# Recurrent and convolution mixing block with gated feed-forward in split float32

A Trainium2 kernel in Tile, and a series of changes to it. Each change is traced through the code, then its result is given.

The kernel runs a residual block over two halves of 1024 columns: `in_phase` makes twelve recurrent or short-convolution units, `sweeps` projects them out, `up_phase` forms the gated feed-forward, and a second `sweeps` projects down. In every product of weights and activations each fp32 operand is split into a high and a low F32R part, and the parts are multiplied in three matmuls. The projections after `in_phase` use seven block products, and those of `sweeps` take their activations and weight sums from the DRAM blocks `y_d`, `f_d`, `so_d` and `sd_d`. SBUF pages come from tagged pools, among them 28 `act` slots and seven `tmp` slots, and accumulation is in eight PSUM banks. PE and the sync queue keep code order through `tc.manual_schedule`, while the other engines are scheduled by dependency. Stores are queued in `waiting` with a countdown, and each `tick`, made after a weight load or at the end of the kernel, issues those that are due on the sync queue.

## The inputs

The reference program's inputs, by name, type and shape:

~~~text
x: float32 [1, 2048, 1024]
norm1_g: float32 [1, 1024]
w_in: float32 [1, 1024, 3584]
lru_conv_w: float32 [1, 4, 1024]
lru_conv_b: float32 [1, 1024]
lru_wa: float32 [1, 16, 64, 64]
lru_ba: float32 [1, 1024]
lru_wx: float32 [1, 16, 64, 64]
lru_bx: float32 [1, 1024]
lru_lambda: float32 [1, 1024]
sc_conv_w: float32 [1, 3, 512]
w_out: float32 [1, 1536, 1024]
norm2_g: float32 [1, 1024]
w_up: float32 [1, 1024, 6144]
ffn_conv_w: float32 [1, 3, 6144]
w_down: float32 [1, 3072, 1024]
final_g: float32 [1024]
~~~

## The kernel

This version passes the check below.

~~~python
from contextlib import ExitStack
import concourse.bass as bass
import concourse.tile as tile
from concourse import mybir
from concourse._compat import with_exitstack
F32 = mybir.dt.float32
F32R = mybir.dt.float32r
AF = mybir.ActivationFunctionType
ALU = mybir.AluOpType
P = 128
D = 1024
S = 2048
KC = D // P
T = 1024
NB = 512
NH = S // T
NLRU = 8
NSC = 4
NFF = 24
UNITS = [(u[0], int(u[1])) for u in "L0 L1 S0 L2 L3 S1 L4 L5 S2 L6 L7 S3".split()]
EPS = 1e-6
HP = 120
HW = 90
WARM = 11
NOUT = NLRU + NSC
NI = NFF // 2
NO = NOUT // 2
W_OPS = ["W21", "W11", "W22", "W12"]
S_OPS = ["S1", "S2", "S3", "S4"]
F_OPS = ["B11", "B21", "B22", "T1", "T2", "T3", "T4"]
SWEEPS = [
    ("W11", "B11", True),
    ("S1", "T1", False),
    ("S2", "T2", True),
    ("W12", "B21", False),
    ("S3", "T3", True),
    ("S4", "B22", False),
    ("W22", "T4", True),
]
TAKEN = [
    [("11", 1, False)],
    [("12", 1, False), ("22", -1, False)],
    [("12", 1, False)],
    [("11", 1, True)],
    [("22", -1, True)],
    [("12", 1, True)],
    [("21", -1, True)],
]
PLACE = {"11": (0, 0), "12": (0, 1), "21": (1, 0), "22": (1, 1)}
O_G1, O_G2, O_GF = 0, 8, 16
O_LCW = 24
O_LCB = O_LCW + 32
O_BA = O_LCB + 8
O_BX = O_BA + 8
O_LAM = O_BX + 8
O_SCW = O_LAM + 8
O_FCW = O_SCW + 12
NPAR = O_FCW + 144
@with_exitstack
def block_kernel(
    ctx: ExitStack,
    tc: tile.TileContext,
    xT: bass.AP,
    w_in: bass.AP,
    w_gate: bass.AP,
    w_out: bass.AP,
    w_up: bass.AP,
    w_down: bass.AP,
    par: bass.AP,
    yT: bass.AP,
):
    nc = tc.nc
    ctx.enter_context(tc.manual_schedule(engines={mybir.EngineType.PE, mybir.EngineType.SP}))
    cp = ctx.enter_context(tc.tile_pool(name="cp", bufs=1))
    sb = ctx.enter_context(tc.tile_pool(name="sb", bufs=1))
    ub = ctx.enter_context(tc.tile_pool(name="ub", bufs=1))
    dr = ctx.enter_context(tc.tile_pool(name="dr", bufs=1, space=bass.MemoryType.DRAM))
    pp = ctx.enter_context(tc.tile_pool(name="pp", bufs=8, space=bass.MemoryType.PSUM))
    prm = cp.tile([P, NPAR], F32, name="prm")
    nc.sync.dma_start(prm, par)
    ones = cp.tile([P, P], F32, name="ones")
    nc.gpsimd.memset(ones, 1.0 / D)
    ones_r = cp.tile([P, P], F32R, name="ones_r")
    nc.scalar.activation(ones_r, ones, AF.Copy)
    eps = cp.tile([P, 1], F32, name="eps")
    nc.gpsimd.memset(eps, EPS)
    c8 = cp.tile([P, NLRU], F32, name="c8")
    nc8 = cp.tile([P, NLRU], F32, name="nc8")
    xl_halo = cp.tile([P, NLRU, 3], F32, name="xl_halo")
    h_last = cp.tile([P, NLRU], F32, name="h_last")
    p_halo = cp.tile([P, NSC, 2], F32, name="p_halo")
    u_halo = cp.tile([P, 2 * NFF, 2], F32, name="u_halo")
    def blocks(name, ops, n):
        return {o: [dr.tile([P, 2, NB], F32, name=f"{name}_{o}_{k}") for k in range(n // 2)] for o in ops}
    y_d = [blocks(f"y_d{h}", F_OPS, NO) for h in range(NH)]
    f_d = [blocks(f"f_d{h}", F_OPS, NI) for h in range(NH)]
    so_d = blocks("so_d", S_OPS, NO)
    sd_d = blocks("sd_d", S_OPS, NI)
    x2_d = [[dr.tile([2, P, T], F32, name=f"x2_d{h}_{m}") for m in range(KC // 2)] for h in range(NH)]
    x3_d = [dr.tile([2, P, T], F32, name=f"x3_d{m}") for m in range(KC // 2)]
    def col(o):
        return prm[:, o : o + 1]
    def page(name, tag, bufs):
        return sb.tile([P, 2, NB], F32, name=name, tag=tag, bufs=bufs)
    def act(name):
        return page(name, "act", 28)
    def wpage(name):
        return page(name, "w", 10)
    def tmp(name):
        return page(name, "tmp", 7)
    def big(name, side):
        return ub.tile([P, T + 3], F32, name=name, tag="ab"[side], bufs=2)
    def raw_tile(name):
        return sb.tile([P, 6, NB], F32, name=name, tag="wr", bufs=2)
    def pst(name):
        return pp.tile([P, NB], F32, name=name, tag="ps")
    def pst2(name):
        return [pst(f"{name}_b{b}") for b in range(T // NB)]
    def flat(t):
        return t.rearrange("p a b -> p (a b)")
    def r32(ap):
        return ap.bitcast(F32R)
    def blk(b):
        return slice(b * NB, (b + 1) * NB)
    def decay_rates():
        z = cp.tile([P, NLRU], F32, name="dz")
        t = cp.tile([P, NLRU], F32, name="dt")
        e = cp.tile([P, NLRU], F32, name="de")
        s2 = cp.tile([P, NLRU], F32, name="ds2")
        lam = prm[:, O_LAM : O_LAM + NLRU]
        nc.vector.tensor_scalar(z, lam, -1.0, None, ALU.mult)
        nc.vector.tensor_tensor(z, z, lam, ALU.max)
        nc.scalar.activation(t, z, AF.Tanh, scale=1.0 / 16.0)
        nc.vector.tensor_scalar(e, t, 1.0, None, ALU.add)
        nc.vector.reciprocal(e, e)
        nc.vector.tensor_scalar(t, t, -1.0, 1.0, ALU.mult, ALU.add)
        nc.vector.tensor_tensor(e, e, t, ALU.mult)
        for _ in range(3):
            nc.vector.tensor_tensor(e, e, e, ALU.mult)
        nc.vector.tensor_scalar(t, e, 2.0, None, ALU.add)
        nc.vector.reciprocal(t, t)
        nc.vector.tensor_tensor(t, t, e, ALU.mult)
        nc.vector.tensor_tensor(s2, t, t, ALU.mult)
        nc.vector.tensor_scalar(e, s2, 1.0 / 21.0, None, ALU.mult)
        for k in range(9, 0, -1):
            nc.vector.scalar_tensor_tensor(e, e, 1.0 / (2 * k + 1), s2, ALU.add, ALU.mult)
        nc.vector.scalar_tensor_tensor(e, e, 1.0, t, ALU.add, ALU.mult)
        nc.vector.tensor_scalar(t, lam, -1.0, 0.0, ALU.mult, ALU.max)
        nc.vector.scalar_tensor_tensor(t, e, 2.0, t, ALU.mult, ALU.add)
        nc.vector.tensor_scalar(c8, t, 8.0, None, ALU.mult)
        nc.vector.tensor_scalar(nc8, t, -8.0, None, ALU.mult)
    waiting = []
    def defer(n, dst, src):
        waiting.append([n, dst, src])
    def tick():
        for w in waiting:
            w[0] -= 1
        due = [w for w in waiting if w[0] <= 0]
        waiting[:] = [w for w in waiting if w[0] > 0]
        for _, dst, src in due:
            nc.sync.dma_start(dst, src)
    def split(hi, lo, src):
        nc.scalar.activation(r32(hi), src, AF.Copy)
        nc.vector.tensor_tensor(r32(lo), src, hi, ALU.subtract)
    def mm3(ps, w, x, first, last):
        (whi, wlo), (xhi, xlo) = w, x
        for i, (a, b) in enumerate(((whi, xhi), (whi, xlo), (wlo, xhi))):
            nc.tensor.matmul(ps, r32(a), r32(b), start=(first and i == 0), stop=(last and i == 2))
    gate_raw = {}
    def load_parts(src, name, parts, gate=None):
        tile_ = raw_tile(f"wr_{name}")
        raw = flat(tile_)
        hi = flat(wpage(f"wh_{name}"))
        lo = flat(wpage(f"wl_{name}"))
        n = T // parts
        for i in range(parts):
            ks = slice(i * n, (i + 1) * n)
            nc.sync.dma_start(raw[:, ks], src[:, ks])
            with tc.high_priority(offset=HW):
                split(hi[:, ks], lo[:, ks], raw[:, ks])
            if gate is not None and i == 0:
                gate_raw[gate] = tile_[:, 4, : 2 * P]
                nc.sync.dma_start(gate_raw[gate], w_gate[gate])
            yield hi, lo
    def load_weights(src, name, gate=None):
        out = next(load_parts(src, name, 1, gate))
        tick()
        return out
    def wcol(hl, k):
        s = slice(k * P, (k + 1) * P)
        return hl[0][:, s], hl[1][:, s]
    def product_step(ps, w, x, first, last):
        (whi, wlo), (xhi, xlo) = w, x
        for i, (a, b) in enumerate(((whi, xhi), (whi, xlo), (wlo, xhi))):
            for t in range(T // NB):
                nc.tensor.matmul(
                    ps[t], r32(a), r32(b[:, blk(t)]), start=(first and i == 0), stop=(last and i == 2)
                )
    def product(ps, wts, acts):
        n = len(acts)
        for k in range(n):
            product_step(ps, wcol(wts, k), acts[k], k == 0, k == n - 1)
    def add_square(acc, src, first, name, eng):
        if first:
            nc.scalar.activation(acc, src, AF.Square)
        else:
            sq = flat(tmp(f"sq_{name}"))[:, : src.shape[-1]]
            nc.scalar.activation(sq, src, AF.Square)
            eng.tensor_tensor(acc, acc, sq, ALU.add)
    def mean_split(acc, name):
        n = acc.shape[-1]
        hi = flat(tmp(f"rh_{name}"))[:, :n]
        lo = flat(tmp(f"rl_{name}"))[:, :n]
        with tc.high_priority(offset=HP):
            split(hi, lo, acc)
        return hi, lo
    def inv_rms(acc, name, parts=None):
        n = acc.shape[-1]
        terms = parts or mean_split(acc, name)
        pss = [pst(f"ms_{name}_{t}") for t in range(0, n, NB)]
        for i, x in enumerate(terms):
            for b, p in enumerate(pss):
                nc.tensor.matmul(p, ones_r, r32(x[:, blk(b)]), start=i == 0, stop=i == len(terms) - 1)
        with tc.high_priority(offset=HP):
            y = flat(tmp(f"ry_{name}"))[:, :n]
            for b, p in enumerate(pss):
                nc.scalar.activation(y[:, blk(b)], p, AF.Abs_reciprocal_sqrt, bias=eps)
                nc.vector.scalar_tensor_tensor(acc[:, blk(b)], p, EPS, y[:, blk(b)], ALU.add, ALU.mult)
            nc.vector.scalar_tensor_tensor(acc, acc, -0.5, y, ALU.mult, ALU.mult)
            nc.vector.scalar_tensor_tensor(acc, acc, 1.5, y, ALU.add, ALU.mult)
        return acc
    def with_halo(name, n, half, store, side):
        t = big(name, side)
        if half == 0:
            nc.gpsimd.memset(t[:, 0:n], 0.0)
        else:
            nc.gpsimd.tensor_copy(t[:, 0:n], store)
        return t
    def keep_halo(t, n, half, store):
        if half < NH - 1:
            nc.gpsimd.tensor_copy(store, t[:, T : T + n])
    def conv(dst, src, taps, o_w, bias=None):
        last = taps - 1
        if bias is None:
            nc.scalar.activation(dst, src[:, last : last + T], AF.Copy, scale=col(o_w + last))
        else:
            nc.scalar.activation(dst, src[:, last : last + T], AF.Identity, scale=col(o_w + last), bias=bias)
        for k in range(last - 1, -1, -1):
            nc.vector.scalar_tensor_tensor(dst, src[:, k : k + T], col(o_w + k), dst, ALU.mult, ALU.add)
    def lru_conv(c, half, ps, rs):
        xl = with_halo(f"xl{half}_{c}", 3, half, xl_halo[:, c, :], c % 2)
        evac(xl[:, 3 : 3 + T], ps, rs)
        keep_halo(xl, 3, half, xl_halo[:, c, :])
        cv = flat(act(f"cv{half}_{c}"))
        conv(cv, xl, 4, O_LCW + 4 * c, bias=col(O_LCB + c))
        xc = (flat(act(f"xch{half}_{c}")), flat(act(f"xcl{half}_{c}")))
        split(xc[0], xc[1], cv)
        return xc, cv
    def lru_gate(c, half, ps, rs):
        g = flat(act(f"g{half}_{c}"))
        evac(g, ps, rs)
        return g
    def gate_weights(c, half):
        raw = gate_raw[c]
        gw = flat(act(f"gw{half}_{c}"))
        hi, lo = gw[:, 0 : 2 * P], gw[:, 2 * P : 4 * P]
        with tc.high_priority(offset=HW):
            split(hi, lo, raw)
        return hi, lo
    def lru_gates(c, half, xc, gw):
        pss = []
        for g, name in enumerate("ri"):
            ps = pst2(f"z{name}{half}_{c}")
            product_step(ps, wcol(gw, g), xc, True, True)
            pss.append(ps)
        return pss
    def lru_scan(c, half, cv, g, ps_r, ps_i):
        n = f"{half}_{c}"
        r, i, a = (flat(act(f"{x}{n}")) for x in "ria")
        with tc.high_priority(offset=HP):
            for dst, ps, o in ((r, ps_r, O_BA), (i, ps_i, O_BX)):
                for b, p in enumerate(ps):
                    nc.scalar.activation(dst[:, blk(b)], p, AF.Sigmoid, bias=col(o + c))
        nc.vector.tensor_tensor(i, i, cv, ALU.mult)
        m = cv
        nc.scalar.activation(a, r, AF.Exp, scale=nc8[:, c : c + 1])
        nc.scalar.activation(m, r, AF.Tanh, scale=c8[:, c : c + 1])
        nc.scalar.activation(r, a, AF.Square)
        nc.vector.scalar_tensor_tensor(m, r, 1.0, m, ALU.add, ALU.mult)
        nc.scalar.activation(m, m, AF.Sqrt)
        nc.vector.tensor_tensor(i, i, m, ALU.mult)
        h = r
        init = 0.0 if half == 0 else h_last[:, c : c + 1]
        nc.vector.tensor_tensor_scan(h, a, i, init, ALU.mult, ALU.add)
        if half < NH - 1:
            nc.gpsimd.tensor_copy(h_last[:, c : c + 1], h[:, T - 1 : T])
        nc.scalar.activation(g, g, AF.Gelu_apprx_tanh)
        nc.vector.tensor_tensor(h, g, h, ALU.mult)
        return h
    def in_product(o, half, acts):
        ps = pst2(f"zin{half}_{o}")
        product(ps, load_weights(w_in[o], f"in{half}_{o}", o - NLRU if NLRU <= o < 2 * NLRU else None), acts)
        return ps
    def evac(dst, ps, rs):
        with tc.high_priority(offset=HP):
            for b, p in enumerate(ps):
                nc.vector.tensor_tensor(dst[:, blk(b)], p, rs[:, blk(b)], ALU.mult)
    def sc_first(s, half, acts, rs, ps):
        cc = flat(act(f"cc{half}_{s}"))
        evac(cc, ps, rs)
        ps = in_product(24 + s, half, acts)
        pr = with_halo(f"pr{half}_{s}", 2, half, p_halo[:, s, :], 0)
        evac(pr[:, 2 : 2 + T], ps, rs)
        nc.vector.tensor_tensor(pr[:, 2 : 2 + T], pr[:, 2 : 2 + T], cc, ALU.mult)
        keep_halo(pr, 2, half, p_halo[:, s, :])
        return pr
    def sc_second(s, half, acts, rs, pr):
        ps = in_product(16 + s, half, acts)
        sbt = flat(act(f"sb{half}_{s}"))
        evac(sbt, ps, rs)
        cv = flat(act(f"sv{half}_{s}"))
        conv(cv, pr, 3, O_SCW + 3 * s)
        nc.vector.tensor_tensor(cv, cv, sbt, ALU.mult)
        return cv
    def x_prep(half, k, parts=1):
        x = (flat(act(f"x{half}_{k}")) if half == 0 else big(f"x{half}_{k}", k % 2))[:, :T]
        hi = flat(act(f"xh{half}_{k}"))
        lo = flat(act(f"xl{half}_{k}"))
        g = col(O_G1 + k)
        n = T // parts
        for i in range(parts):
            ts = slice(i * n, (i + 1) * n)
            nc.sync.dma_start(x[:, ts], xT[k, :, half * T + i * n : half * T + (i + 1) * n])
            nc.scalar.activation(r32(hi[:, ts]), x[:, ts], AF.Copy, scale=g)
            nc.vector.scalar_tensor_tensor(r32(lo[:, ts]), x[:, ts], g, hi[:, ts], ALU.mult, ALU.subtract)
        return hi, lo, x
    def x_square(half, k, acc, x):
        add_square(acc, x, k == 0, f"a{half}_{k}", nc.vector)
    def first_product(unit):
        kind, c = unit
        return c if kind == "L" else 20 + c
    def in_phase(half, acts, acc, between):
        if half == 0:
            acts = []
            loads = [load_parts(w_in[o], f"in{half}_{o}", KC // 2, g) for o, g in ((0, None), (NLRU, 0))]
            wts = [None, None]
            pss = [pst2(f"zin{half}_{o}") for o in (0, NLRU)]
            xs = []
            for k in range(KC):
                for i, ld in enumerate(loads):
                    wts[i] = next(ld, wts[i])
                hi, lo, x = x_prep(half, k, 2 if k == 0 else 1)
                acts.append((hi, lo))
                xs.append(x)
                for ps, wt in zip(pss, wts):
                    product_step(ps, wcol(wt, k), acts[k], k == 0, k == KC - 1)
            for k in range(KC):
                x_square(half, k, acc, xs[k])
        else:
            pss = [in_product(o, half, acts) for o in (0, NLRU)]
        parts = mean_split(acc, f"a{half}")
        gw = gate_weights(0, half)
        ps_2 = in_product(1, half, acts) if half == 0 else None
        rs = inv_rms(acc, f"a{half}", parts)
        xc, cv = lru_conv(0, half, pss[0], rs)
        if half == 0:
            decay_rates()
        cur = (xc, cv, lru_gate(0, half, pss[1], rs))
        ps_n = None
        for n, (kind, c) in enumerate(UNITS):
            nxt = UNITS[n + 1] if n + 1 < len(UNITS) else None
            if kind == "L":
                if len(cur) < 3:
                    cur = (*cur, lru_gate(c, half, in_product(NLRU + c, half, acts), rs))
                xc, cv, g = cur
                ps_n = ps_2 or in_product(first_product(nxt), half, acts)
                ps_2 = None
                ps_g = in_product(NLRU + nxt[1], half, acts) if n == 0 else None
                if n > 0:
                    gw = gate_weights(c, half)
                gates = lru_gates(c, half, xc, gw)
                if nxt[0] == "L":
                    cur = lru_conv(nxt[1], half, ps_n, rs)
                    if ps_g is not None:
                        cur = (*cur, lru_gate(nxt[1], half, ps_g, rs))
                y = lru_scan(c, half, cv, g, *gates)
            else:
                pr = sc_first(c, half, acts, rs, ps_n)
                y = sc_second(c, half, acts, rs, pr)
                if nxt is not None:
                    ps_n = in_product(first_product(nxt), half, acts)
                    cur = lru_conv(nxt[1], half, ps_n, rs)
            if n % 2 == 0:
                put(y_d[half], 5 if n < NOUT - 2 else 4, n // 2, "B11", y[:, blk(0)])
                even = y
            else:
                c, d = flat(tmp(f"yc{half}_{n}")), flat(tmp(f"yd{half}_{n}"))
                combine(y_d[half], 5, n // 2, even, y, c, d)
            between(n)
    def put(dst, when, i, op, src):
        defer(when, dst[op][i // 2][:, i % 2, :], src)
    def combine(dst, when, i, a, b, c, d):
        t0, t1 = blk(0), blk(1)
        nc.vector.tensor_tensor(c[:, t0], a[:, t0], a[:, t1], ALU.subtract)
        nc.vector.tensor_tensor(d[:, t0], b[:, t1], a[:, t1], ALU.subtract)
        nc.vector.scalar_tensor_tensor(c[:, t1], c[:, t0], -1.0, b[:, t1], ALU.mult, ALU.subtract)
        nc.vector.scalar_tensor_tensor(d[:, t1], c[:, t1], -1.0, b[:, t0], ALU.mult, ALU.subtract)
        for op, src in zip(
            ("T1", "T2", "B21", "T3", "B22", "T4"), (c[:, t0], c[:, t1], b[:, t0], d[:, t0], b[:, t1], d[:, t1])
        ):
            put(dst, when, i, op, src)
    def add_squares(acc, t, i, r, name):
        a = acc[:, blk(t)]
        sq = tmp(f"sq_{name}_{t}_{i}")
        nc.scalar.activation(flat(sq), flat(r), AF.Square)
        if i == 0:
            nc.vector.tensor_tensor(a, sq[:, 0, :], sq[:, 1, :], ALU.add)
        else:
            nc.vector.tensor_tensor(a, a, sq[:, 0, :], ALU.add)
            nc.vector.tensor_tensor(a, a, sq[:, 1, :], ALU.add)
    def res_page(name, side):
        return ub.tile([P, 2, NB], F32, name=name, tag="ab"[side], bufs=2)
    def x_residual(half, alloc):
        def get(key, p):
            mh, t = PLACE[key]
            r = alloc(key, f"xr{half}_{key}_{p}")
            c = 4 * mh + 2 * p
            o = half * T + t * NB
            nc.sync.dma_start(r, xT[c : c + 2, :, o : o + NB].rearrange("m p c -> p m c"))
            return r
        return get
    def store_pair(dst, t, r, when=1):
        defer(when, dst[:, :, blk(t)].rearrange("m p c -> p m c"), r)
    def h_prep(half, k, rs):
        a = big(f"ha{half}_{k}", 0)[:, :T]
        b = big(f"hb{half}_{k}", 0)[:, :T]
        for t, kk in ((a, k), (b, k + 4)):
            nc.sync.dma_start(t, x2_d[half][kk // 2][kk % 2])
            nc.vector.scalar_tensor_tensor(t, t, col(O_G2 + kk), rs, ALU.mult, ALU.mult)
        c = flat(tmp(f"hc{half}_{k}"))
        q = flat(tmp(f"hq{half}_{k}"))[:, :NB]
        t0, t1 = blk(0), blk(1)
        nc.vector.tensor_tensor(c[:, t0], a[:, t0], a[:, t1], ALU.subtract)
        nc.vector.scalar_tensor_tensor(c[:, t1], c[:, t0], -1.0, b[:, t1], ALU.mult, ALU.subtract)
        nc.vector.tensor_tensor(a[:, t1], b[:, t1], a[:, t1], ALU.subtract)
        nc.vector.scalar_tensor_tensor(q, c[:, t1], -1.0, b[:, t0], ALU.mult, ALU.subtract)
        out = {}
        for t, names in ((a, ("B11", "T3")), (b, ("B21", "B22")), (c, ("T1", "T2"))):
            hi, lo = act(f"hh{names[0]}{half}_{k}"), act(f"hl{names[0]}{half}_{k}")
            split(flat(hi), flat(lo), t)
            for i, n in enumerate(names):
                out[n] = (hi[:, i, :], lo[:, i, :])
        t4 = act(f"ht{half}_{k}")
        split(t4[:, 0, :], t4[:, 1, :], q)
        out["T4"] = (t4[:, 0, :], t4[:, 1, :])
        return out
    def up_weights(half, j):
        n = f"up{half}_{j}"
        raw = raw_tile(f"wr_{n}")
        for dst, ch in ((raw[:, 1:4:2, :], j), (raw[:, 0:3:2, :], NFF + j)):
            nc.sync.dma_start(dst, w_up[ch].rearrange("p (h c) -> p h c", h=2))
        tick()
        def two(lo_i, hi_i, name):
            src = raw[:, lo_i : hi_i + 1 : hi_i - lo_i, :]
            hi, lo = wpage(f"wh{name}_{n}"), wpage(f"wl{name}_{n}")
            split(hi, lo, src)
            return [(hi[:, i, :], lo[:, i, :]) for i in range(2)]
        def add(o, a, b):
            nc.vector.tensor_tensor(raw[:, o, :], raw[:, a, :], raw[:, b, :], ALU.add)
        add(4, 2, 0)
        w11, s1 = two(1, 4, "a")
        add(5, 4, 1)
        w12, s2 = two(3, 5, "b")
        add(1, 1, 0)
        s3, w22 = two(1, 2, "c")
        add(0, 5, 3)
        d = wpage(f"whd_{n}")
        split(d[:, 0, :], d[:, 1, :], raw[:, 0, :])
        return {"W11": w11, "W12": w12, "W22": w22, "S1": s1, "S2": s2, "S3": s3, "S4": (d[:, 0, :], d[:, 1, :])}
    class Pair:
        def __init__(self, half, j, hs, wt):
            self.half, self.j, self.hs, self.wt = half, j, hs, wt
            self.x, self.a, self.c = None, None, None
        def run(self, ps, w, x, first, last):
            hi, lo = self.wt[w]
            for k in range(4):
                s = slice(k * P, (k + 1) * P)
                f, l = first and k == 0, last and k == 3
                for i, (p, o) in enumerate(((hi, 0), (hi, 1), (lo, 0))):
                    nc.tensor.matmul(
                        ps,
                        r32(p[:, s]),
                        r32(self.hs[k][x][o]),
                        start=f and i == 0,
                        stop=l and i == 2,
                        skip_group_check=True,
                    )
        def copy(self, dst):
            with tc.high_priority(offset=HP):
                nc.scalar.activation(dst, self.x, AF.Copy)
        def add(self, dst, ps):
            with tc.high_priority(offset=HP):
                nc.vector.tensor_tensor(dst, ps, dst, ALU.add)
        def begin(self):
            n = f"{self.half}_{self.j}"
            self.ug = with_halo(f"ug{n}", 2, self.half, u_halo[:, self.j, :], 0)
            self.un = with_halo(f"un{n}", 2, self.half, u_halo[:, NFF + self.j, :], 1)
            self.g = [self.ug[:, 2 + b * NB : 2 + (b + 1) * NB] for b in range(2)]
            self.n = [self.un[:, 2 + b * NB : 2 + (b + 1) * NB] for b in range(2)]
            self.x = pst(f"zx{n}")
            self.run(self.x, "W11", "B11", True, False)
            self.copy(self.g[0])
        def sum1(self):
            self.c = pst(f"zc{self.half}_{self.j}")
            self.run(self.c, "S1", "T1", True, False)
        def second(self):
            a = pst(f"za{self.half}_{self.j}")
            self.run(a, "W12", "B21", True, True)
            self.add(self.g[0], a)
        def middle(self, between):
            self.run(self.x, "S2", "T2", False, False)
            self.copy(self.g[1])
            between()
            self.run(self.x, "S3", "T3", False, False)
            self.copy(self.n[1])
            self.add(self.n[1], self.c)
        def fourth(self):
            self.run(self.x, "W22", "T4", False, True)
            self.copy(self.n[0])
            keep_halo(self.un, 2, self.half, u_halo[:, NFF + self.j, :])
        def end(self):
            self.run(self.c, "S4", "B22", False, True)
            self.add(self.g[1], self.c)
            keep_halo(self.ug, 2, self.half, u_halo[:, self.j, :])
    even = []
    def up_rest(half, j, ug, un):
        cg, cu = flat(tmp(f"cg{half}_{j}")), flat(tmp(f"cu{half}_{j}"))
        conv(cu, un, 3, O_FCW + 3 * (NFF + j))
        conv(cg, ug, 3, O_FCW + 3 * j)
        nc.scalar.activation(cg, cg, AF.Gelu_apprx_tanh)
        nc.vector.scalar_tensor_tensor(cu, cg, -1.0, cu, ALU.mult, ALU.mult)
        when = {NFF - 2: 3, NFF - 1: 6}.get(j, 1)
        if j % 2 == 0:
            put(f_d[half], when, j // 2, "B11", cu[:, blk(0)])
            even.append(cu)
        else:
            combine(f_d[half], when, j // 2, even.pop(), cu, cg, flat(tmp(f"tt{half}_{j}")))
    def up_phase(half, hs, between):
        wts = [up_weights(half, 0), up_weights(half, 1)]
        cur = Pair(half, 0, hs, wts[0])
        cur.begin()
        cur.sum1()
        for j in range(NFF):
            if j + 2 < NFF:
                wts.append(up_weights(half, j + 2))
            nxt = Pair(half, j + 1, hs, wts[j + 1]) if j + 1 < NFF else None
            if nxt is None:
                cur.middle(cur.sum1)
                cur.second()
                cur.fourth()
            else:
                cur.middle(cur.second)
                nxt.begin()
                cur.fourth()
                if j + 2 < NFF:
                    nxt.sum1()
            cur.end()
            up_rest(half, j, cur.ug, cur.un)
            cur = nxt
            between(j)
    SUMS = (("S1", "W21", "W22"), ("S3", "W21", "W11"), ("S2", "S1", "W11"), ("S4", "S2", "W12"))
    def sums_at(stages, also=None):
        def between(n):
            if also is not None:
                also(n)
            for k, src, dst, i2 in stages.get(n, ()):
                o, a, b = SUMS[k // 2]
                t = dst[o][i2]
                if k % 2 == 0:
                    old = src[W_OPS.index(a), i2] if a in W_OPS else flat(dst[a][i2])
                    nc.scalar.dma_start(flat(t), old)
                else:
                    nc.gpsimd.dma_start(flat(t), src[W_OPS.index(b), i2], accum_op=ALU.add, max_dma_last_dim=2 * T)
        return between
    def sweeps(half, wsrc, fsrc, ni, name, residual, done, beside, tail=0):
        keep = None
        res = {}
        step = 0
        for s, (wo, fo, on_x) in enumerate(SWEEPS):
            if s == 0:
                xs = [pst(f"{name}x{half}_{m}") for m in range(4)]
            ps = xs if on_x else [pst(f"{name}y{half}_{s}_{m}") for m in range(4)]
            first, last = s == 0 or not on_x, s == len(SWEEPS) - 1
            held = []
            def mm(ms, wt, ft, i, k):
                for m in ms:
                    c = slice(m * P, (m + 1) * P)
                    w = (wt[0][:, k, c], wt[1][:, k, c])
                    for n, (p, x) in enumerate(((w[0], ft[0]), (w[0], ft[1]), (w[1], ft[0]))):
                        nc.tensor.matmul(
                            ps[m],
                            r32(p),
                            r32(x[:, k, :]),
                            start=first and i == 0 and n == 0,
                            stop=(last or not on_x) and i == ni - 1 and n == 2,
                            skip_group_check=True,
                        )
            for i2 in range(ni // 2):
                raw = raw_tile(f"wr_{name}{half}_{s}_{i2}")
                nc.sync.dma_start(raw[:, 0:2, :], wsrc(wo, i2))
                nc.sync.dma_start(raw[:, 2:4, :], fsrc[fo][i2])
                tick()
                parts = []
                with tc.high_priority(offset=HW):
                    for o, n in ((0, "w"), (2, "f")):
                        hi, lo = wpage(f"{n}h_{name}{half}_{s}_{i2}"), wpage(f"{n}l_{name}{half}_{s}_{i2}")
                        split(hi, lo, raw[:, o : o + 2, :])
                        parts.append((hi, lo))
                if i2 == 1:
                    for key, _, _ in TAKEN[s]:
                        if key not in res:
                            res[key] = [residual(key, p) for p in range(2)]
                for k in range(2):
                    if last and 2 * i2 + k >= ni - tail:
                        held.append((*parts, 2 * i2 + k, k))
                    else:
                        mm(range(4), *parts, 2 * i2 + k, k)
                beside(step)
                step += 1
            for m in range(4):
                for h in held:
                    mm((m,), *h)
                for key, sign, final in TAKEN[s]:
                    r = res[key][m // 2][:, m % 2, :]
                    with tc.high_priority(offset=HP):
                        nc.vector.tensor_tensor(r, r, ps[m], ALU.add if sign > 0 else ALU.subtract)
                    if final:
                        done(key, m, res[key][m // 2])
    def nothing(_):
        pass
    warm = pst("warm")
    for i in range(WARM):
        nc.tensor.matmul(warm[:, :P], ones, ones, start=True, stop=True)
    def acc_tile(name):
        return flat(tmp(f"ss_{name}"))
    ss1 = [None, None]
    ss2 = [None, None]
    ss1[0] = acc_tile("a0")
    out_sums = {}
    for k in range(8):
        out_sums[k + 1] = [(k, w_out, so_d, i2) for i2 in range(NO // 2)]
    in_phase(0, None, ss1[0], sums_at(out_sums))
    x1 = []
    ss1[1] = acc_tile("a1")
    ss2[0] = acc_tile("b0")
    def x1_beside(s):
        if s % 2 == 0 and 2 <= s <= 2 * KC:
            hi, lo, x = x_prep(1, len(x1))
            x_square(1, len(x1), ss1[1], x)
            x1.append((hi, lo))
    def wsrc(w, sums):
        def get(o, i2):
            if o in W_OPS:
                return w[W_OPS.index(o), i2].rearrange("p (k c) -> p k c", k=2)
            return sums[o][i2]
        return get
    def store_done(dst, acc, name):
        def done(key, m, r):
            if m % 2 == 0:
                return
            mh, t = PLACE[key]
            store_pair(dst[2 * mh + m // 2], t, r, 2 if key == "21" else 4)
            add_squares(acc, t, 0 if key in ("11", "22") and m == 1 else 1, r, f"{name}{key}{m}")
        return done
    out_w = wsrc(w_out, so_d)
    sweeps(
        0,
        out_w,
        y_d[0],
        NO,
        "o",
        x_residual(0, lambda key, n: act(n)),
        store_done(x2_d[0], ss2[0], "b0"),
        x1_beside,
    )
    rs2 = [[], []]
    def late_mean(acc, name, out, first):
        held = []
        def between(n):
            if n == first:
                held.append(mean_split(acc, name))
            elif n == first + 1:
                out.append(inv_rms(acc, name, held[0]))
        return between
    in_phase(
        1,
        x1,
        ss1[1],
        sums_at({k + 3: [(k, w_down, sd_d, i2) for i2 in range(NI // 2)] for k in range(8)}, late_mean(ss2[0], "b0", rs2[0], 1)),
    )
    hs = [[], []]
    ss2[1] = acc_tile("b1")
    def h_beside(half, at):
        def beside(s):
            if s in at:
                hs[half].append(h_prep(half, len(hs[half]), rs2[half][0]))
        return beside
    def res_alloc(key, n):
        return res_page(n, 1) if key == "12" else tmp(n) if key == "21" else act(n)
    sweeps(
        1,
        out_w,
        y_d[1],
        NO,
        "o",
        x_residual(1, res_alloc),
        store_done(x2_d[1], ss2[1], "b1"),
        h_beside(0, (2, 6, 10, 15)),
    )
    up_phase(0, hs[0], late_mean(ss2[1], "b1", rs2[1], 1))
    ss3 = acc_tile("c0")
    down_w = wsrc(w_down, sd_d)
    def down_residual(half, alloc):
        def get(key, p):
            mh, t = PLACE[key]
            r = alloc(key, f"x2r{half}_{key}_{p}")
            nc.sync.dma_start(r, x2_d[half][2 * mh + p][:, :, blk(t)].rearrange("m p c -> p m c"))
            return r
        return get
    sweeps(
        0,
        down_w,
        f_d[0],
        NI,
        "d",
        down_residual(0, lambda key, n: res_page(n, "21 12".split().index(key)) if key in ("21", "12") else act(n)),
        store_done(x3_d, ss3, "c0"),
        h_beside(1, (4, 12, 25, 34)),
    )
    rs3 = []
    up_phase(1, hs[1], late_mean(ss3, "c0", rs3, 1))
    def scaled(ap, m, rs):
        nc.vector.scalar_tensor_tensor(ap, ap, col(O_GF + m), rs, ALU.mult, ALU.mult)
    accl = [flat(tmp(f"ss_l{t}"))[:, :NB] for t in range(2)]
    kept = {}
    terms = []
    def down1_beside(s):
        if s >= 4 and s % 4 == 0 and s // 4 <= KC // 2:
            i = s // 4 - 1
            for m in range(2):
                t = act(f"fx{i}_{m}")
                nc.sync.dma_start(flat(t), x3_d[i][m])
                scaled(flat(t), 2 * i + m, rs3[0])
                defer(1, yT[2 * i + m, :, 0:T], flat(t))
        if s == 6 * (NI // 2) + 1:
            finish_block(1, inv_rms(accl[1], "l1"))
    def finish_block(t, rs):
        for key in ("12", "22") if t else ("11", "21"):
            mh = PLACE[key][0]
            for p, r in enumerate(kept[key]):
                for m in range(2):
                    scaled(r[:, m, :], 4 * mh + 2 * p + m, rs)
                c = 4 * mh + 2 * p
                o = T + t * NB
                defer(4, yT[c : c + 2, :, o : o + NB].rearrange("m p c -> p m c"), r)
    def down1_done(key, m, r):
        t = PLACE[key][1]
        if m % 2 == 0:
            kept.setdefault(key, []).append(r)
        with tc.high_priority(offset=HP if key == "21" else 0):
            if key == "21" and m == 3:
                sq = flat(tmp("sq_last"))[:, :NB]
                nc.scalar.activation(sq, r[:, 1, :], AF.Square)
                terms.extend(mean_split(sq, "l2"))
                return
            add_square(accl[t], r[:, m % 2, :], key in ("11", "22") and m == 0, f"l{key}_{m}", nc.vector)
            if key == "21" and m == 2:
                terms.extend(mean_split(accl[0], "l0"))
    sweeps(1, down_w, f_d[1], NI, "d", down_residual(1, lambda key, n: act(n)), down1_done, down1_beside, tail=4)
    finish_block(0, inv_rms(accl[0], "l0", terms))
    while waiting:
        tick()
def _cols(a):
    import numpy as np
    a = np.asarray(a)
    return a.reshape(-1, P).T
def _taps(a):
    import numpy as np
    a = np.asarray(a)
    k, c = a.shape
    return a.reshape(k, c // P, P).transpose(2, 1, 0).reshape(P, -1)
def _blocks(w, n):
    import numpy as np
    w = w.reshape(n // 2, 2, 2, P, 2, NB)
    at = ((1, 0), (0, 0), (1, 1), (0, 1))
    return np.stack([w[:, :, kh, :, mh].transpose(0, 2, 1, 3).reshape(n // 2, P, T) for mh, kh in at])
def _arrange(i):
    import numpy as np
    f = {k: np.asarray(v) for k, v in i.items()}
    x = f["x"]
    out = {}
    out["xT"] = x[0].T.reshape(KC, P, S)
    out["w_in"] = f["w_in"][0].reshape(KC, P, 28, P).transpose(2, 1, 0, 3).reshape(28, P, D)
    wg = np.zeros((NLRU, P, 2, P), x.dtype)
    for g, name in enumerate(("lru_wa", "lru_wx")):
        w = f[name][0].reshape(NLRU, 2, 64, 64)
        wg[:, 0:64, g, 0:64] = w[:, 0]
        wg[:, 64:128, g, 64:128] = w[:, 1]
    out["w_gate"] = wg.reshape(NLRU, P, 2 * P)
    w = f["w_out"][0].reshape(NOUT, P, D)
    out["w_out"] = _blocks(w[[c if kind == "L" else NLRU + c for kind, c in UNITS]], NO)
    out["w_down"] = _blocks(f["w_down"][0], NI)
    out["w_up"] = f["w_up"][0].reshape(KC, P, 2 * NFF, P).transpose(2, 1, 0, 3).reshape(2 * NFF, P, D)
    out["par"] = np.concatenate(
        [
            _cols(f["norm1_g"][0]),
            _cols(f["norm2_g"][0]),
            _cols(f["final_g"]),
            _taps(f["lru_conv_w"][0]),
            _cols(f["lru_conv_b"][0]),
            _cols(f["lru_ba"][0]),
            _cols(f["lru_bx"][0]),
            _cols(f["lru_lambda"][0]),
            _taps(f["sc_conv_w"][0]),
            _taps(f["ffn_conv_w"][0]),
        ],
        axis=1,
    )
    return {k: np.ascontiguousarray(v) for k, v in out.items()}
_INS = ["xT", "w_in", "w_gate", "w_out", "w_up", "w_down", "par"]
def kernel(**inputs):
    import numpy as np
    import concourse.bacc as bacc
    from concourse.bass_utils import run_bass_kernel_spmd
    nc = bacc.Bacc("TRN2", target_bir_lowering=False, num_devices=1, dynamic_dma_scratch_size=1024)
    arranged = _arrange(inputs)
    arrays, args = {}, []
    for name in _INS:
        a = arranged[name]
        arrays[f"in_{name}"] = a
        args.append(nc.dram_tensor(f"in_{name}", a.shape, mybir.dt.from_np(a.dtype), kind="ExternalInput").ap())
    args.append(nc.dram_tensor("out_yT", (KC, P, S), F32, kind="ExternalOutput").ap())
    with tile.TileContext(nc) as tc:
        block_kernel(tc, *args)
    r = run_bass_kernel_spmd(nc, [arrays], core_ids=[0])
    y = r.results[0]["out_yT"]
    return np.ascontiguousarray(y.reshape(D, S).T).reshape(1, S, D)
~~~

## The check

Each version is built for the chip and then run in the instruction-level simulator with its race detector on. The run must end, and the outputs must be finite and agree with the reference within bounds. A version can fail by a data race (a PSUM bank conflict among them), a semaphore race, a deadlock, NaN or inf, wrong values, a read of memory that it has not written, or a refusal by the build. The simulator fills memory that was never written with NaN and refuses most reads of bytes that still belong to an earlier tile. Tile gives a tile its slot at its first write; tiles of one tag take their slots in the order in which the code first writes them, while other ready work may be reordered; a deadlock over slots is found when the kernel is built.

## Change 1, to the kernel above

~~~diff
--- before.py
+++ after.py
@@ -395,7 +395,7 @@
                 even = y
             else:
                 c, d = flat(tmp(f"yc{half}_{n}")), flat(tmp(f"yd{half}_{n}"))
-                combine(y_d[half], 5, n // 2, even, y, c, d)
+                combine(y_d[half], 4, n // 2, even, y, c, d)
             between(n)
     def put(dst, when, i, op, src):
         defer(when, dst[op][i // 2][:, i % 2, :], src)
@@ -568,19 +568,23 @@
             up_rest(half, j, cur.ug, cur.un)
             cur = nxt
             between(j)
-    SUMS = (("S1", "W21", "W22"), ("S3", "W21", "W11"), ("S2", "S1", "W11"), ("S4", "S2", "W12"))
-    def sums_at(stages, also=None):
+    def sums(src, dst, i):
+        a, b, c = tmp(f"sa{i}"), tmp(f"sb{i}"), tmp(f"sc{i}")
+        for o, t in zip(W_OPS, (a[:, 0, :], a[:, 1, :], b[:, 0, :], b[:, 1, :])):
+            nc.sync.dma_start(t, src[W_OPS.index(o), i // 2].rearrange("p (k c) -> p k c", k=2)[:, i % 2, :])
+        add = nc.vector.tensor_tensor
+        add(c[:, 0, :], a[:, 0, :], b[:, 0, :], ALU.add)
+        add(c[:, 1, :], c[:, 0, :], a[:, 1, :], ALU.add)
+        add(a[:, 0, :], a[:, 0, :], a[:, 1, :], ALU.add)
+        add(b[:, 1, :], c[:, 1, :], b[:, 1, :], ALU.add)
+        for o, t in zip(S_OPS, (c[:, 0, :], c[:, 1, :], a[:, 0, :], b[:, 1, :])):
+            put(dst, 2, i, o, t)
+    def sums_at(at, also=None):
         def between(n):
             if also is not None:
                 also(n)
-            for k, src, dst, i2 in stages.get(n, ()):
-                o, a, b = SUMS[k // 2]
-                t = dst[o][i2]
-                if k % 2 == 0:
-                    old = src[W_OPS.index(a), i2] if a in W_OPS else flat(dst[a][i2])
-                    nc.scalar.dma_start(flat(t), old)
-                else:
-                    nc.gpsimd.dma_start(flat(t), src[W_OPS.index(b), i2], accum_op=ALU.add, max_dma_last_dim=2 * T)
+            if n in at:
+                sums(*at[n])
         return between
     def sweeps(half, wsrc, fsrc, ni, name, residual, done, beside, tail=0):
         keep = None
@@ -646,10 +650,7 @@
     ss1 = [None, None]
     ss2 = [None, None]
     ss1[0] = acc_tile("a0")
-    out_sums = {}
-    for k in range(8):
-        out_sums[k + 1] = [(k, w_out, so_d, i2) for i2 in range(NO // 2)]
-    in_phase(0, None, ss1[0], sums_at(out_sums))
+    in_phase(0, None, ss1[0], sums_at({n: (w_out, so_d, n - 2) if n < 2 + NO else (w_down, sd_d, n - 2 - NO) for n in range(2, 11)}))
     x1 = []
     ss1[1] = acc_tile("a1")
     ss2[0] = acc_tile("b0")
@@ -696,7 +697,7 @@
         1,
         x1,
         ss1[1],
-        sums_at({k + 3: [(k, w_down, sd_d, i2) for i2 in range(NI // 2)] for k in range(8)}, late_mean(ss2[0], "b0", rs2[0], 1)),
+        sums_at({n: (w_down, sd_d, n + 1) for n in range(2, 11)}, late_mean(ss2[0], "b0", rs2[0], 1)),
     )
     hs = [[], []]
     ss2[1] = acc_tile("b1")
~~~

The change forms the `w_out` and `w_down` block sums in SBUF `tmp` pages, stores them to `so_d` and `sd_d` through `put`, and shortens the countdown in `combine` for `y_d`. Two things are to be checked: whether each sync load in `sums` finds a `tmp` slot whose releasing stores precede it on that queue, and whether the three pages hold `S1` to `S4` when stored.

In the second `in_phase`, `ss_a1` and `ss_b0` stay in two of the seven `tmp` slots. `combine` takes two pages at each odd unit, and `sums` takes three after units 2 to 10. `sums` stores count 2, and every unit from 3 to 11 makes two or three ticks, so they stand on the sync queue before the next `sums` loads. `yc` and `yd` count 4, and the two units after an odd unit make 5, 5, 4, 5 and 4 ticks, so those stores also precede the `sums` loads two units on. The peak is 2 + 2 + 3 = 7. In the first `in_phase` only `ss_a0` stays, so the peak there is 6. The `late_mean` pages of units 1 and 2 are freed by engine work, not by stores.

The loads put `W21`, `W11` in `a` and `W22`, `W12` in `b`. `c` becomes W21 + W22, which is S1, then S1 + W11, which is S2. `a[:, 0, :]` becomes W21 + W11, S3, after S1 has read it, and `b[:, 1, :]` becomes S2 + W12, S4. The `zip` with `S_OPS` names them in that order, and each store depends on its add.

Verdict: it passes the check.

Result: the version passed the check.

## Change 2, on top of change 1

~~~diff
--- before.py
+++ after.py
@@ -395,7 +395,7 @@
                 even = y
             else:
                 c, d = flat(tmp(f"yc{half}_{n}")), flat(tmp(f"yd{half}_{n}"))
-                combine(y_d[half], 4, n // 2, even, y, c, d)
+                combine(y_d[half], 5, n // 2, even, y, c, d)
             between(n)
     def put(dst, when, i, op, src):
         defer(when, dst[op][i // 2][:, i % 2, :], src)
~~~

The change raises the countdown that `in_phase` passes to `combine` for the `y_d` stores from four ticks to five. Two things are to be checked: whether the stores from `yc` and `yd` are issued before any sync load in `sums` that needs their `tmp` slots, and whether the last `y_d` blocks are stored before `sweeps` loads them.

In the second `in_phase`, `ss_a1` and `ss_b0` keep two of the seven `tmp` slots, since both are read later as scale factors. Unit 5 queues the stores from its `yc` and `yd` with a countdown of 5. Units 6 and 7 call `in_product` twice each, four ticks in all, so one remains. Unit 6's `sums` stores, counting 2, do go out. Unit 7's `combine` writes another `yc` and `yd`, and six pages are held.

`between(7)` runs `sums` with i = 8. The `sa8` loads take the seventh slot, and the first `sb8` load needs an eighth. The stores that free unit 5's pages are issued at the first tick of unit 8, behind that load on the sync queue, which `tc.manual_schedule` keeps in code order. The load waits for the stores and the stores wait behind the load. In the first `in_phase` only `ss_a0` is held, so `sb5` still fits.

The last `y_d` blocks are placed in time: unit 11's `T1` store belongs to step 4 of `sweeps`, and its load to step 5.

Verdict: it deadlocks.

Result: the version deadlocked.

~~~text
DeadlockException: Deadlock detected!
Tile pr1_3_5822 (needed by I-5823, InstTensorCopy from kernel.py::237) is waiting for a slot of tag 'a' of pool 'ub' (bufs=2); all of that tag's slots are held by pr1_2_5249, xl1_6_5379.
Tile sb8_5174 (needed by I-5178, InstDMACopy from kernel.py::574) is waiting for a slot of tag 'tmp' of pool 'sb' (bufs=7); all of that tag's slots are held by sa8_5173, ss_a1_2689, ss_b0_2690, yc1_5_4813, yc1_7_5167, yd1_5_4814, yd1_7_5168.
If the tiles on a line above must be live at the same time, raise bufs= for their tag or give some of them another tag.
  line 844, in kernel: with tile.TileContext(nc) as tc:
~~~

## Change 3, to the kernel above

~~~diff
--- before.py
+++ after.py
@@ -155,9 +155,8 @@
     def tick():
         for w in waiting:
             w[0] -= 1
-        due = [w for w in waiting if w[0] <= 0]
-        waiting[:] = [w for w in waiting if w[0] > 0]
-        for _, dst, src in due:
+        while waiting and waiting[0][0] <= 0:
+            _, dst, src = waiting.pop(0)
             nc.sync.dma_start(dst, src)
     def split(hi, lo, src):
         nc.scalar.activation(r32(hi), src, AF.Copy)
~~~

The change makes `tick` issue due stores only from the head of `waiting`, so an entry never passes one queued before it. Two things are to be checked: whether every store to `y_d`, `f_d`, `x2_d` and `x3_d` still precedes the load that reads it, and whether no store that releases a slot is held behind a sync load that waits for that slot.

Each `tick` lowers every entry, so the head rule delays an entry only where one queued earlier is due later. In `in_phase` all count 5 except unit 10's `B11` with 4, and unit 9's entries have 3 left then. Units 21, 22 and 23 of `up_phase` leave 1, 3 and 6. `store_pair` queues `11`, `22`, `12` with 4 and `21` with 2, with three or six ticks between keys, so `12` has at most 1 left when `21` joins. The first `yT` entries, 1, stand behind unit 23's, which also have 1 left. Queue order is due order throughout, so each entry leaves at its own tick: unit 10's `B11` at step 1, loaded at step 2; unit 11's `T1` at step 4, loaded at step 5. The `21` stores leave at the second tick of the next phase, before any load of the `x2_d` or `x3_d` blocks that they fill.

The residual loads into `act` at steps 1 and 4 follow those steps' ticks, which issue the stores from the last two `y` pages. The `tmp` residual pages load at step 19, after every `yc` and `yd` store.

Verdict: it passes the check.

Result: the version passed the check.

## Change 4, to the kernel above

~~~diff
--- before.py
+++ after.py
@@ -391,7 +391,7 @@
                     ps_n = in_product(first_product(nxt), half, acts)
                     cur = lru_conv(nxt[1], half, ps_n, rs)
             if n % 2 == 0:
-                put(y_d[half], 5 if n < NOUT - 2 else 4, n // 2, "B11", y[:, blk(0)])
+                put(y_d[half], 5, n // 2, "B11", y[:, blk(0)])
                 even = y
             else:
                 c, d = flat(tmp(f"yc{half}_{n}")), flat(tmp(f"yd{half}_{n}"))
~~~

The change gives the `B11` store of every even unit in `in_phase` a countdown of five ticks, including the last even unit, which had four. Two things are to be checked: whether the source `y` keeps its `act` slot without blocking later sync work until the store is issued, and whether the last `B11` store to `y_d` precedes the load of that block in `sweeps`.

For unit 10, `y` is the `r` page that `lru_scan` returns in tag `act`, and it is now held one tick longer. PE's last `in_product` frees the sixteen `xh` and `xl` pages, so the two residual pages loaded at step 1 of `sweeps` find room among 28 slots. The sync queue is not blocked.

Unit 10 is block index 5, so its store fills `[:, 1, :]` of `y_d[0]["B11"][2]`. Its countdown starts at 5. Unit 11 calls `in_product` twice, which leaves 3. The first sweep is `("W11", "B11", True)` with three steps, and each step issues its two loads before `tick()`. Step 0 leaves 2 and step 1 leaves 1. Step 2 issues `nc.sync.dma_start(raw[:, 2:4, :], fsrc[fo][i2])` with `i2` = 2, and only the tick after it brings the count to 0.

The load stands before the store in code, so no dependency makes it wait. Half of the block, 128 x 512 elements, has never been written, and the load reads NaN there. On a chip it would fetch whatever that DRAM held. The second half's sweep repeats the fault on `y_d[1]`, but comes later.

Verdict: it produces NaN or inf.

Result: the version produced NaN or inf.

~~~text
NonfiniteError: y_d0_B11_2_87 has 65536 nan elements, 50%
~~~

## Change 5, on top of change 1

~~~diff
--- before.py
+++ after.py
@@ -578,13 +578,14 @@
         add(a[:, 0, :], a[:, 0, :], a[:, 1, :], ALU.add)
         add(b[:, 1, :], c[:, 1, :], b[:, 1, :], ALU.add)
         for o, t in zip(S_OPS, (c[:, 0, :], c[:, 1, :], a[:, 0, :], b[:, 1, :])):
-            put(dst, 2, i, o, t)
-    def sums_at(at, also=None):
+            put(dst, 3, i, o, t)
+    def sums_at(src, dst, at, also=None):
         def between(n):
             if also is not None:
                 also(n)
-            if n in at:
-                sums(*at[n])
+            for i, m in enumerate(at):
+                if m == n:
+                    sums(src, dst, i)
         return between
     def sweeps(half, wsrc, fsrc, ni, name, residual, done, beside, tail=0):
         keep = None
@@ -650,7 +651,7 @@
     ss1 = [None, None]
     ss2 = [None, None]
     ss1[0] = acc_tile("a0")
-    in_phase(0, None, ss1[0], sums_at({n: (w_out, so_d, n - 2) if n < 2 + NO else (w_down, sd_d, n - 2 - NO) for n in range(2, 11)}))
+    in_phase(0, None, ss1[0], sums_at(w_out, so_d, range(2, 2 + NO)))
     x1 = []
     ss1[1] = acc_tile("a1")
     ss2[0] = acc_tile("b0")
@@ -697,7 +698,7 @@
         1,
         x1,
         ss1[1],
-        sums_at({n: (w_down, sd_d, n + 1) for n in range(2, 11)}, late_mean(ss2[0], "b0", rs2[0], 1)),
+        sums_at(w_down, sd_d, (0, 1, 2, 2, 3, 4, 5, 5, 6, 7, 8, 8), late_mean(ss2[0], "b0", rs2[0], 1)),
     )
     hs = [[], []]
     ss2[1] = acc_tile("b1")
~~~

The change moves all `sd_d` sums into the second `in_phase`, some units running `sums` twice, and raises the countdown of their stores to three. Two things are to be checked: whether all `so_d` and `sd_d` blocks are stored before `sweeps` loads them, and whether the seven `tmp` slots let each `sums` load proceed without waiting on a store queued behind it.

`range(2, 2 + NO)` runs i = 0 to 5 at units 2 to 7, and the tuple's twelve entries run i = 0 to 11 by unit 8. Three ticks place the last `so_d` store in unit 8 and the last `sd_d` store in unit 10, both before the `sweeps` that load them. That place holds.

In the first `in_phase`, `between(2)` queues the stores for i = 0 with 3. Unit 3 makes two ticks: the first issues unit 1's `combine` stores, and after the second the `sums` entries have 1 left. Unit 3's `combine` takes `yc` and `yd`. With `ss_a0`, `sa0`, `sb0` and `sc0` six slots are held, `sa1` takes the seventh, and the first `sb1` load needs an eighth. The stores that free `sa0`, `sb0` and `sc0` are issued at unit 4's first tick, behind that load on the in-order sync queue. Each waits for the other.

The second `in_phase` has the same fault at unit 1, where `ss_a1`, `ss_b0`, three pages of i = 0, `yc` and `yd` fill all seven, but its code comes later.

Verdict: it deadlocks.

Result: the version deadlocked.

~~~text
DeadlockException: Deadlock detected!
Tile pr0_2_2031 (needed by I-2032, InstMemset from kernel.py::235) is waiting for a slot of tag 'a' of pool 'ub' (bufs=2); all of that tag's slots are held by pr0_1_1442, xl0_4_1578.
Tile sb1_1200 (needed by I-1204, InstDMACopy from kernel.py::574) is waiting for a slot of tag 'tmp' of pool 'sb' (bufs=7); all of that tag's slots are held by sa0_1008, sa1_1199, sb0_1009, sc0_1010, ss_a0_271, yc0_3_1193, yd0_3_1194.
If the tiles on a line above must be live at the same time, raise bufs= for their tag or give some of them another tag.
  line 845, in kernel: with tile.TileContext(nc) as tc:
~~~
